# A change to a kernel

A Trainium2 kernel in Tile for eight cores. Each change is traced through the code before it is run; then its result is given, and at the end why.

## The inputs

From the reference program:

~~~python
D_MODEL = 1024
BATCH = 1
SEQ = 1024
DEPTH = 1
DSA_HEADS = D_MODEL // 128
DSA_HEAD_DIM = 64
DSA_LATENT = D_MODEL // 8
IDX_HEADS = 4
IDX_DIM = 32
TOPK_MAX = 256
DIFF_HEADS = D_MODEL // 256
DIFF_QK_DIM = 64
DIFF_V_DIM = 2 * DIFF_QK_DIM
DSA_OUT = DSA_HEADS * DSA_HEAD_DIM
DIFF_OUT = DIFF_HEADS * DIFF_V_DIM
MIX_WIDTH = DSA_OUT + DIFF_OUT
IN_SPLITS = (DSA_HEADS * DSA_HEAD_DIM,
             DSA_LATENT,
             IDX_HEADS * IDX_DIM,
             IDX_DIM,
             IDX_HEADS,
             DIFF_HEADS * 2 * DIFF_QK_DIM,
             DIFF_HEADS * 2 * DIFF_QK_DIM,
             DIFF_HEADS * DIFF_V_DIM)
IN_WIDTH = sum(IN_SPLITS)
Q_BLOCK = 128
N_GROUPS = 4
EXPERTS_PER_GROUP = 8
N_EXPERTS = N_GROUPS * EXPERTS_PER_GROUP
EXPERT_TOPK = 2
D_EXPERT = D_MODEL // 4
EPS = 1e-6
kernel_name = "hybrid_dsa_diffattn_hmoe_block"
_drawn_inputs = setup_float32
def setup_float32(seed: int = 0) -> dict:
    key = jax.random.key(0)
    ks = jax.random.split(key, 26)
    f32 = jnp.float32
    D = D_MODEL
    def nrm(k, shape, std):
        return jax.random.normal(k, shape, f32) * std
    def gain(k, shape):
        return 1.0 + 0.05 * jax.random.normal(k, shape, f32)
    return {
        "x": nrm(ks[0], (BATCH, SEQ, D), 1.0),
        "c": nrm(ks[1], (BATCH, D), 1.0),
        "w_ada": nrm(ks[2], (DEPTH, D, 6 * D), 0.5 * D ** -0.5),
        "b_ada": nrm(ks[3], (DEPTH, 6 * D), 0.02),
        "g_attn": gain(ks[4], (DEPTH, D)),
        "w_in": nrm(ks[5], (DEPTH, D, IN_WIDTH), D ** -0.5),
        "g_kv": gain(ks[6], (DEPTH, DSA_LATENT)),
        "w_uk": nrm(ks[7], (DEPTH, DSA_HEADS, DSA_LATENT, DSA_HEAD_DIM), DSA_LATENT ** -0.5),
        "w_uv": nrm(ks[8], (DEPTH, DSA_HEADS, DSA_LATENT, DSA_HEAD_DIM), DSA_LATENT ** -0.5),
        "lam_q1": nrm(ks[9], (DEPTH, DIFF_QK_DIM), 0.1),
        "lam_k1": nrm(ks[10], (DEPTH, DIFF_QK_DIM), 0.1),
        "lam_q2": nrm(ks[11], (DEPTH, DIFF_QK_DIM), 0.1),
        "lam_k2": nrm(ks[12], (DEPTH, DIFF_QK_DIM), 0.1),
        "g_sub": gain(ks[13], (DEPTH, DIFF_V_DIM)),
        "w_out": nrm(ks[14], (DEPTH, MIX_WIDTH, D), MIX_WIDTH ** -0.5),
        "g_moe": gain(ks[15], (DEPTH, D)),
        "w_group": nrm(ks[16], (DEPTH, D, N_GROUPS), D ** -0.5),
        "b_group": nrm(ks[17], (DEPTH, N_GROUPS), 0.01),
        "w_router": nrm(ks[18], (DEPTH, D, N_EXPERTS), D ** -0.5),
        "b_router": nrm(ks[19], (DEPTH, N_EXPERTS), 0.01),
        "w_gate": nrm(ks[20], (DEPTH, N_EXPERTS, D, D_EXPERT), D ** -0.5),
        "w_up": nrm(ks[21], (DEPTH, N_EXPERTS, D, D_EXPERT), D ** -0.5),
        "w_down": nrm(ks[22], (DEPTH, N_EXPERTS, D_EXPERT, D), D_EXPERT ** -0.5),
        "g_final": gain(ks[23], (D,)),
    }
def setup_float32(seed=0):
    import zlib
    import numpy as np
    out = dict(_drawn_inputs(seed))
    spreads = {}
    factors = {'g_kv': 7.386,
     'lam_q1': 8.0,
     'lam_k1': 8.0,
     'lam_k2': 43.744,
     'g_sub': 5.134,
     'g_moe': 3.457,
     'b_group': 8.0,
     'b_router': 8.0,
     'lam_q2': 8.0}
    for name, (base, spread) in spreads.items():
        noise = np.random.default_rng([zlib.crc32(name.encode()), seed]).standard_normal(out[name].shape)
        drawn = base * np.exp(spread * noise) if base else spread * noise
        out[name] = __import__('jax').numpy.asarray(drawn.astype(out[name].dtype))
    for name, factor in factors.items():
        out[name] = (out[name] * factor).astype(out[name].dtype)
    return out
def setup_inputs():
    return {k: jnp.asarray(v).astype(jnp.bfloat16) for k, v in setup_float32(0).items()}
~~~

## The kernel

This version passes the check below. Parts that the changes do not touch are left out, as marked.

~~~python
import ml_dtypes
import numpy as np
import concourse.bass as bass
import concourse.tile as tile
from concourse import mybir
from concourse.kernels.custom_comms.mesh import (
    tile_mesh_allgather_device,
    tile_mesh_alltoall_device,
)
F32 = mybir.dt.float32
BF = mybir.dt.bfloat16
F16 = mybir.dt.float16
I32 = mybir.dt.int32
ALU = mybir.AluOpType
AF = mybir.ActivationFunctionType
AX = mybir.AxisListType
GROUPS = [list(range(8))]
EPS = 1e-6
NB = 14
NC_ = 9
# ... lines 21 to 29 left out
def kernel(tc, ins, outs):
    nc = tc.nc
    V, S, T, G = nc.vector, nc.scalar, nc.tensor, nc.gpsimd
    out = outs[0]
    pid = nc.sync.partition_id()
    c_qtok = nc.inline_tensor(
        (8 * np.arange(128)[None, :] + np.arange(8)[:, None]).astype(np.float32), name="cst_qtok"
    )
    kt = np.broadcast_to(np.arange(1024, dtype=np.float16)[None, :], (128, 1024))
    c_kt = nc.inline_tensor(np.ascontiguousarray(kt), name="cst_ktok")
    al = np.zeros((40, 5120), np.float32)
    al[0, 0:1024] = 8 * (np.arange(1024) // 8)
    al[1, 0:1024] = np.arange(1024) % 8
    al[32:40, 0:1024] = 1.0
    for i in range(8):
        al[0:2, 1024 + 128 * i : 1152 + 128 * i] = 8.0 * 2.0 ** -(2 * (i % 4) + i // 4 + 1)
# ... lines 46 to 52 stand in the diff
    cc[:, 512] = np.arange(128)
    cc[:, 513:521] = 128 * np.arange(8)[None, :] + np.arange(128)[:, None] + 1
# ... lines 55 to 60 stand in the diff
    psA = tc.tile_pool(name="psA", bufs=2, space=bass.MemoryType.PSUM)
    psB = tc.tile_pool(name="psB", bufs=4, space=bass.MemoryType.PSUM)
    dr = tc.tile_pool(name="dr", bufs=1, space=bass.MemoryType.DRAM)
    with moe_w as mw, const as cp, psA as pa, psB as pb, dr as dp:
        def big():
            return pa.tile([128, 1024], F32, name="big")
        def one(dt=F32, n=512):
            return pb.tile([128, n], dt, name="one")
        with tc.tile_pool(name="att", bufs=1) as ap_, tc.tile_pool(name="wk", bufs=2) as wk:
# ... lines 70 to 72 left out
            pj = prj_cm.__enter__()
            ct = cp.tile([128, 1], BF, name="ct")
            nc.sync.dma_start(ct[:], ins["c"][:, :].rearrange("o p -> p o"))
            x = cp.tile([128, 1024], BF, name="x")
# ... lines 77 to 83 stand in the diff
            vecs = cp.tile([66, 128], BF, name="vecs")
            nc.scalar.dma_start(vecs[0:48, :], ins["b_ada"][0].rearrange("(j p) -> j p", p=128))
            nc.scalar.dma_start(vecs[48:56, :], ins["g_attn"][0].rearrange("(j p) -> j p", p=128))
            nc.scalar.dma_start(vecs[56:64, :], ins["g_moe"][0].rearrange("(j p) -> j p", p=128))
            nc.scalar.dma_start(vecs[64:65, :], ins["g_kv"][:, :])
            nc.scalar.dma_start(vecs[65:66, :], ins["g_sub"][:, :])
            ktok = ap_.tile([128, 1024], F16, name="ktok")
            wg = mw.tile([128, 4, 8, 512], BF, name="wg")
            wd = mw.tile([128, 4, 2, 1024], BF, name="wd")
            wa = wg[:, 0:2].rearrange("p a b c -> p (a b c)")[:, 0:6144]
# ... lines 94 to 100 left out
            alk = ap_.tile([128, 4096], BF, name="alk")
# ... lines 102 to 105 left out
            onesb = cp.tile([128, 128], BF, name="onesb")
# ... lines 107 to 111 left out
            identb = cp.tile([128, 128], BF, name="identb")
# ... lines 113 to 115 left out
            trib = cp.tile([128, 128], BF, name="trib")
# ... lines 117 to 148 left out
            pv = pb.tile([128, 66], BF, name="one")
# ... lines 150 to 152 left out
            mod0 = wk.tile([128, 48], F32, name="mod0")
            V.tensor_reduce(mod0[:], modg[:].rearrange("p r j -> p j r"), AX.X, ALU.add)
            mod = cp.tile([128, 48], F32, name="mod")
            V.tensor_tensor(mod[:], mod0[:], vT[:, 0:48], ALU.add)
            A1 = cp.tile([128, 8], F32, name="A1")
            V.scalar_tensor_tensor(A1[:], mod[:, 8:16], 1.0, vT[:, 48:56], ALU.add, ALU.mult)
            A2 = cp.tile([128, 8], F32, name="A2")
            V.scalar_tensor_tensor(A2[:], mod[:, 32:40], 1.0, vT[:, 56:64], ALU.add, ALU.mult)
            gs08 = cp.tile([128, 1], F32, name="gs08")
            V.tensor_scalar(gs08[:], vT[:, 65:66], 0.8, None, ALU.mult)
# ... lines 163 to 187 stand in the diff
                n = 0
                for k in range(8):
                    for t in range(2):
                        T.matmul(dst, cols(k), h16[:, t, k, :], start=(n == 0), stop=(n == 15))
                        n += 1
            def split(hi, lo, src):
                S.copy(hi, src)
                V.tensor_tensor(lo, src, hi, ALU.subtract)
            wik4 = pj.tile([128, 8, 4, 32], BF, name="wik4")
            V.tensor_copy(wik4[:], w_in[:, :, 768:800].unsqueeze(2).to_broadcast([128, 8, 4, 32]))
# ... lines 198 to 205 left out
            w_uv = ap_.tile([128, 8, 64], BF, name="w_uv")
            nc.sync.dma_start(w_uv[:], ins["w_uv"][0].rearrange("h c d -> c h d"))
            lamv = ap_.tile([128, 4, 64], BF, name="lamv")
            for i, n in enumerate(("lam_q1", "lam_k1", "lam_q2", "lam_k2")):
                nc.sync.dma_start(lamv[:, i, :], ins[n][0].partition_broadcast(128))
            gfin = cp.tile([128, 1024], BF, name="gfin")
            nc.sync.dma_start(gfin[:], ins["g_final"][:].partition_broadcast(128))
            rb = cp.tile([128, 36], BF, name="rb")
            nc.sync.dma_start(rb[:, 0:4], ins["b_group"][0].partition_broadcast(128))
            nc.sync.dma_start(rb[:, 4:36], ins["b_router"][0].partition_broadcast(128))
# ... lines 216 to 225 stand in the diff
            S.copy(sb1[:, 0:128], p[:, 0:128])
            for g in (32, 96):
                V.tensor_tensor(sb1[g : g + 32, 0:128], p[g : g + 32, 0:128], sb1[g : g + 32, 0:128], ALU.subtract)
            p = one()
            projT(p[:, 0:128], lambda k: w_in[:, k, 512:640])
            sq = wk.tile([128, 128], F32, name="sq")
            S.square(sq[:], p[:, 0:128])
            p2 = one()
            T.matmul(p2[:, 0:128], ones32[:], sq[:], start=True, stop=True)
            rl = wk.tile([128, 128], F32, name="rl")
# ... lines 236 to 241 left out
            K1 = kg.tile([128, 8, 384], F16, name="K1")
            tile_mesh_allgather_device(tc, K1[:], sb1[:], "R p f -> S p R f", replica_groups=GROUPS)
            iqS = ap_.tile([128, 4, 128], F16, name="iqS")
# ... lines 245 to 252 left out
            for k in range(8):
                for t in range(2):
                    T.matmul(p[:, 0:4], h16[:, t, k, :], w_in[:, k, 800:804], start=(n == 0), stop=(n == 15))
                    n += 1
            V.tensor_scalar(iw[:], p[:, 0:4], 0.5 * 32.0**-0.5, None, ALU.mult)
            sb2 = kg.tile([128, 8, 128], F16, name="sb2")
            for f in range(8):
                p = one()
                projT(p[:, 0:128], lambda k: w_in[:, k, 1316 + 128 * f : 1444 + 128 * f])
                S.copy(sb2[:, f, :], p[:, 0:128])
            K2 = kg.tile([128, 8, 1024], F16, name="K2")
# ... lines 264 to 277 stand in the diff
                if h == 0:
                    V.tensor_scalar(sc[:], rel[:].rearrange("p a b -> p (a b)"), iw[:, 0:1], None, ALU.mult)
                else:
                    V.scalar_tensor_tensor(sc[:], rel[:].rearrange("p a b -> p (a b)"), iw[:, h : h + 1], sc[:], ALU.mult, ALU.add)
            dbg(tc, "sc", sc[:])
            dq16 = ap_.tile([128, 2, 4, 128], F16, name="dq16")
            fq16 = ap_.tile([128, 4, 128], F16, name="fq16")
            for f in range(4):
                p = one()
# ... lines 287 to 293 left out
            pu = pb.tile([128, 512], BF, name="one")
# ... lines 295 to 301 left out
            for h in range(8):
                b0 = 64 * (h % 2)
                for t in range(2):
                    T.matmul(
                        pq[:, 512 * (h % 2) + 128 * (h // 2) : 512 * (h % 2) + 128 * (h // 2) + 128],
                        ukT[b0 : b0 + 64, h // 2, :],
                        dq16[b0 : b0 + 64, t, h // 2, :],
                        start=(t == 0),
                        stop=(t == 1),
                    )
            split(qa[:, 0].rearrange("p a b -> p (a b)"), qa[:, 1].rearrange("p a b -> p (a b)"), pq[:])
            prj_cm.__exit__(None, None, None)
            at2_cm = tc.tile_pool(name="at2", bufs=1)
            a2 = at2_cm.__enter__()
            zt_ = a2.tile([128, 2048], BF, name="oln")
            V.memset(zt_[:, 0:1024], 0.0)
            lamt = wk.tile([128, 2, 64], F32, name="lamt")
            V.tensor_tensor(lamt[:], lamv[:, 0:4:2, :], lamv[:, 1:4:2, :], ALU.mult)
            lams = wk.tile([128, 2], F32, name="lams")
            V.tensor_reduce(lams[:], lamt[:], AX.X, ALU.add)
            lame = wk.tile([128, 2], F32, name="lame")
            S.activation(lame[:], lams[:], AF.Exp)
            nlam = cp.tile([128, 1], F32, name="nlam")
            V.tensor_tensor(nlam[:], lame[:, 1:2], lame[:, 0:1], ALU.subtract)
            V.tensor_scalar(nlam[:], nlam[:], -(0.8 - 0.6), None, ALU.add)
            yb = dp.tile([1024, 1024], BF, name="yb")
# ... lines 328 to 333 stand in the diff
                    nc.sync.dma_start(dst, src[:, e, bass.ds(pid, 1), :, :].rearrange("p o k c -> p (o k) c"))
            cbb = a2.tile([128, 1024], BF, name="cbb")
            V.tensor_scalar(cbb[:], ktok[:], qtok[:], NEG, ALU.is_gt, ALU.mult)
            c16 = a2.tile([128, 1024], F16, name="c16")
            V.tensor_scalar(c16[:], ktok[:], qtok[:], -30000.0, ALU.is_gt, ALU.mult)
            kz = a2.tile([128, 1024], F16, name="kz")
            V.tensor_scalar(kz[:], ktok[:], -1.0 / 2048, None, ALU.mult)
            D = wk.tile([128, 1], F32, name="D")
            V.tensor_reduce(D[:], sc[:], AX.X, ALU.max, apply_absolute_value=True)
            V.tensor_scalar(D[:], D[:], 1e-20, None, ALU.max)
            rD = wk.tile([128, 1], F32, name="rD")
# ... lines 345 to 377 stand in the diff
            V.tensor_scalar(jj[:], cnt[:], -1.0, 255.0, ALU.mult, ALU.add)
            oh = wk.tile([128, 8], F32, name="oh")
            V.tensor_scalar(oh[:], cst[:, 521:529], jj[:], None, ALU.is_equal)
            V.tensor_tensor(oh[:], oh[:], t8[:], ALU.mult)
            thr = wk.tile([128, 1], F32, name="thr")
# ... lines 383 to 389 stand in the diff
            wr = cp.tile([128, 8, 36], F32, name="wr")
            G.tensor_copy(wr[:], wrb[:])
            oT = ap_.tile([128, 2, 8, 128], F16, name="oT")
            Vn = a2.tile([128, 2, 8, 128], F16, name="Vn")
            Fv = a2.tile([128, 8, 4, 128], F16, name="Fv")
            def chunk(t, lo_, kc):
                return t[:, :, lo_ + 16 * kc : lo_ + 16 * kc + 16].rearrange("c r p -> c p r")
            KN = a2.tile([128, 2, 1024], F16, name="KN")
            FN = a2.tile([128, 4, 1024], F16, name="FN")
# ... lines 399 to 409 left out
                pz = pb.tile([128, 8, 128], F16, name="one")
# ... lines 411 to 413 left out
            for h in range(4):
                fvn = wk.tile([128, 1024], F16, name="fvn")
                S.copy(
# ... lines 417 to 419 left out
                pz = pb.tile([128, 8, 128], F16, name="one")
                for kc in range(8):
                    T.transpose(pz[:, kc, :], fvn[:, 128 * kc : 128 * kc + 128], ident16[:])
                V.tensor_copy(Fv[:, :, h, :], pz[:])
            kg_cm.__exit__(None, None, None)
            wo_cm = tc.tile_pool(name="wo", bufs=1, side="right")
# ... lines 426 to 431 stand in the diff
                M = wk.tile([128, 8], F32, name="M")
                for i in range(8):
                    p = big()
                    m0 = 64 * (i // 4)
                    for f in range(2):
                        o = p[:, 512 * f : 512 * (f + 1)]
                        A0 = 1024 + 1024 * kind + 128 * i
                        T.matmul(o, alk[:, A0 : A0 + 128], alk[:, 512 * f : 512 * (f + 1)], start=True, stop=False)
                        if dsa:
                            T.matmul(o, qa[:, 0, i, :], KN[:, 0, 512 * f : 512 * f + 512], start=False, stop=True)
# ... lines 442 to 454 left out
                pz = pb.tile([40, 128], BF, name="one")
                T.transpose(pz[:], Mn[:], identb[:])
                R0 = 1024 + 1024 * kind
                R = alk[:, R0 : R0 + 1024].rearrange("p (h q) -> p h q", h=8)
# ... lines 459 to 464 left out
                oln = a2.tile([128, 8, 128], F32, name="oln")
                o2 = [one(), one()]
                d2 = [one(), one()]
                for kc in range(8):
# ... lines 469 to 472 left out
                    for g in range(2):
# ... lines 474 to 480 left out
                        else:
                            for i in range(4 * g, 4 * g + 4):
                                m0 = 64 * (i // 4)
                                T.matmul(
# ... lines 485 to 489 left out
                                    skip_group_check=True,
                                )
                            T.matmul(
# ... lines 493 to 497 left out
                                skip_group_check=True,
# ... lines 499 to 501 left out
                    S.activation(
# ... lines 503 to 505 left out
                        scale=0.125,
                    )
                    for g in range(2):
# ... lines 509 to 516 left out
                        else:
                            for h in range(4):
                                T.matmul(
# ... lines 520 to 524 left out
                                    skip_group_check=True,
# ... lines 526 to 537 left out
                if dsa:
                    ol = a2.tile([128, 2, 1024], F16, name="hT")
                    split(ol[:, 0], ol[:, 1], oln[:].rearrange("p a b -> p (a b)"))
                    po = one()
                    for h in range(8):
                        b0 = 64 * (h % 2)
                        for t in range(2):
                            T.matmul(
# ... lines 546 to 550 left out
                                skip_group_check=True,
# ... lines 552 to 555 left out
                else:
                    ov = oln[:].rearrange("e (m h) q -> e m h q", h=4, m=2)
                    av = wo.tile([128, 4, 128], F32, name="av")
                    V.scalar_tensor_tensor(av[:], ov[:, 1], nlam[:], ov[:, 0], ALU.mult, ALU.add)
                    sqd = wo.tile([128, 512], F32, name="sqd")
                    S.square(sqd[:], av[:].rearrange("p a b -> p (a b)"))
                    ps = one()
                    T.matmul(ps[:], ones32[:], sqd[:], start=True, stop=True)
                    rs = wo.tile([128, 512], F32, name="rs")
# ... lines 565 to 571 stand in the diff
                    split(
                        oT[:, 0, 4:8].rearrange("p a b -> p (a b)"), oT[:, 1, 4:8].rearrange("p a b -> p (a b)"), on[:]
                    )
# ... lines 575 to 580 stand in the diff
                for k in (4, 5, 6, 7, 0, 1, 2, 3):
                    for t in range(2):
                        T.matmul(
# ... lines 584 to 589 left out
            for f in range(2):
                fs = slice(512 * f, 512 * f + 512)
                V.tensor_tensor(x2[:, fs], po[:, fs], ga[:, fs], ALU.mult)
                V.tensor_tensor(x2[:, fs], x2[:, fs], x[:, fs], ALU.add)
            dbg(tc, "x2", x2[:])
            r2 = rstd_of(x2[:], "b")
            xn2 = a2.tile([128, 1024], F32, name="xn")
            V.tensor_scalar(xn2[:], x2[:], r2[:], None, ALU.mult)
# ... lines 598 to 617 stand in the diff
            gmx = wk.tile([128, 4], F32, name="gmx")
            V.tensor_reduce(gmx[:, 0:1], lg[:, 0:4], AX.X, ALU.max)
            V.tensor_scalar(gmx[:, 1:2], gmx[:, 0:1], -1.0, None, ALU.mult)
            ge4 = wk.tile([128, 4], F32, name="ge4")
            S.activation(ge4[:], lg[:, 0:4], AF.Exp, bias=gmx[:, 1:2])
            V.tensor_reduce(gmx[:, 2:3], ge4[:], AX.X, ALU.add)
            V.reciprocal(gmx[:, 3:4], gmx[:, 2:3])
            gn = wk.tile([128, 4], F32, name="gn")
            V.tensor_scalar(gn[:], lg[:, 0:4], gmx[:, 0:1], NEG, ALU.is_lt, ALU.mult)
            em = wk.tile([128, 4, 8], F32, name="em")
# ... lines 628 to 636 left out
            dv = wk.tile([128, 4], F32, name="dv")
            V.tensor_tensor(dv[:, 0:1], e8[:, 1:2], e8[:, 0:1], ALU.subtract)
            S.activation(dv[:, 1:2], dv[:, 0:1], AF.Exp)
            V.tensor_scalar(dv[:, 2:3], dv[:, 1:2], 1.0, None, ALU.add)
            V.reciprocal(dv[:, 3:4], dv[:, 2:3])
            w12 = cp.tile([128, 2], F32, name="w12")
            V.tensor_tensor(w12[:, 0:1], dv[:, 3:4], gmx[:, 3:4], ALU.mult)
            V.tensor_tensor(w12[:, 1:2], w12[:, 0:1], dv[:, 1:2], ALU.mult)
            i8 = wk.tile([128, 8], mybir.dt.uint32, name="i8")
            V.max_index(i8[:], e8[:], emf)
# ... lines 647 to 656 stand in the diff
            V.tensor_scalar(s7[:], i8[:, 0:2], 7, None, ALU.bitwise_and)
            yix = cp.tile([128, 2], I32, name="yix")
# ... lines 659 to 709 stand in the diff
                    for r in range(8):
                        T.matmul(
                            pi[:, e : e + 1],
                            PM[:, r, 128 * e : 128 * e + 128],
                            tokid[:, r : r + 1],
# ... lines 715 to 728 stand in the diff
                for e in range(nb):
                    xe = mk.tile([128, 1024], BF, name="xe%d" % e)
                    G.indirect_dma_start(
                        out=xe[:],
                        out_offset=None,
                        in_=h2d[:],
                        in_offset=bass.IndirectOffsetOnAxis(ap=ti[:, e : e + 1], axis=0),
# ... lines 736 to 751 stand in the diff
                    for dst, c in ((pg, f), (pu_, 2 + f)):
                        for k in range(8):
                            T.matmul(dst[:, 0:n], gw(k, c), xT[:, k, :], start=(k == 0), stop=(k == 7))
                    sg_ = mk.tile([128, n], F32, name="sg_")
                    S.activation(sg_[:], pg[:, 0:n], AF.Silu)
                    V.tensor_tensor(hid[:, f], sg_[:], pu_[:, 0:n], ALU.mult)
                for b in range(nb):
                    py = big()
                    for f in range(2):
                        for k in range(2):
                            T.matmul(
                                py[:, 512 * f : 512 * f + 512],
                                hid[:, k, 128 * b : 128 * b + 128],
                                dw(k, f),
                                start=(k == 0),
                                stop=(k == 1),
                            )
                    ye = mk.tile([128, 1024], BF, name="ye")
                    V.tensor_copy(ye[:, 0:512], py[:, 0:512])
                    S.copy(ye[:, 512:1024], py[:, 512:1024])
                    G.indirect_dma_start(
                        out=yb[:],
                        out_offset=bass.IndirectOffsetOnAxis(ap=to[:, c0 + b : c0 + b + 1], axis=0),
                        in_=ye[:],
                        in_offset=None,
# ... lines 777 to 833 stand in the diff
            )
            yy = mo.tile([128, 2, 1024], BF, name="yy")
            for t in range(2):
                G.indirect_dma_start(
# ... lines 838 to 840 left out
                    in_offset=bass.IndirectOffsetOnAxis(ap=yix[:, t : t + 1], axis=0),
                )
            ys = mo.tile([128, 1024], F32, name="ys")
# ... lines 844 to 858 left out
~~~

## The check

Each version is built for the chip and then run in the instruction-level simulator with its race detector on. The run must end, and the outputs must be finite and agree with the reference within bounds. A version can fail by a data race, a semaphore race, a deadlock, NaN or inf, wrong values, a read of memory that it has not written, or a refusal by the build. The simulator fills memory that was never written with NaN and refuses most reads of bytes that still belong to an earlier tile. Tile gives a tile its slot at its first write; tiles of one tag take their slots in the order in which the code first writes them, while other ready work may be reordered; a deadlock over slots is found when the kernel is built. The race detector takes semaphore waits and drains, with what follows from them, as order. Queue order serves between TensorE's matmuls and transposes, except in the row-tile case below; on another engine it does not order a compute instruction's write after an earlier compute instruction's read, whatever the distance. It also counts as data races, when nothing orders them, two engines on one PSUM bank and 32-partition quadrant, reads included; two matmuls from different row tiles of one tiling mode into one bank and quadrant; and two Pool instructions in which different Q7 cores both read or both write the same 16 partitions, the cores being counted from each operand's start partition. A wait on an engine's compute instruction covers its earlier compute instructions. Most reads of SBUF or PSUM bytes last written under another tensor's name are refused, padding included.

## Change 1, to the kernel above

~~~diff
--- before.py
+++ after.py
@@ -46,7 +46,7 @@
         al[0:2, 2048 + 128 * i : 2176 + 128 * i] = 8.0 * 2.0 ** (-2.0 * (i % 4 + 1))
         al[32 + i, 3072 + 128 * i : 3200 + 128 * i] = 1.0
     c_al = nc.inline_tensor(al[:, 0:4096].astype(ml_dtypes.bfloat16), name="cst_alibi")
-    cc = np.zeros((128, 660), np.float32)
+    cc = np.zeros((128, 980), np.float32)
     cc[:, 0:128] = np.eye(128)
     cc[:, 128:256] = np.triu(np.ones((128, 128)), 1)
     cc[:, 256:512] = np.arange(256)[None, :]
@@ -55,6 +55,12 @@
     cc[:, 521:529] = np.arange(8)[None, :]
     cc[:, 529:545] = np.repeat(128.0 + 256 * np.arange(4), 4)[None, :]
     cc[:, 545:549] = 128 * np.arange(4)[None, :]
+    cc[:, 549:581] = (8 * np.arange(4)[None, :] + np.arange(8)[:, None]).reshape(1, 32)
+    lm = np.zeros((5, 4, 4))
+    for e in range(5):
+        lm[e, :, 0:e] = 1
+    cc[:, 581:661] = lm.reshape(1, 80)
+    cc[:, 661:917] = np.arange(512, 768)[None, :]
     c_cc = nc.inline_tensor(cc, name="cst_all")
     moe_w = tc.tile_pool(name="moew", bufs=1)
     const = tc.tile_pool(name="const", bufs=1)
@@ -77,7 +83,7 @@
             nc.sync.dma_start(
                 x[:], ins["x"][0].rearrange("(p r) d -> p r d", r=8)[:, bass.ds(pid, 1), :].rearrange("p o d -> p (o d)")
             )
-            cst = cp.tile([128, 660], F32, name="cst")
+            cst = cp.tile([128, 980], F32, name="cst")
             nc.scalar.dma_start(cst[:], c_cc[:, :])
             ident = cst[:, 0:128]
             iot = cst[:, 256:512]
@@ -163,25 +169,24 @@
             for i, (a, b) in enumerate(((1316, 1828), (1828, 2340), (0, 512), (804, 1316))):
                 V.tensor_copy(w_in[:, 0, a : a + 1], mod[:, i : i + 1])
                 nc.sync.dma_start(w_in[:, :, a:b], wsrc[:, :, a:b])
-            gd = dp.tile([24, 128], F32, name="gd")
+            gd = dp.tile([32, 128], F32, name="gd")
+            gsrc = cp.tile([128, 32], F32, name="gsrc")
             ga = cp.tile([128, 1024], F32, name="ga")
             gm = cp.tile([128, 1024], F32, name="gm")
             hT = pj.tile([128, 8, 128], F32, name="hT")
             h16 = pj.tile([128, 2, 8, 128], F16, name="h16")
             def modulate(dst, src, A, b0):
-                for j in (0, 4, 1, 5, 2, 6, 3, 7):
-                    pj_ = src[:, 128 * j : 128 * (j + 1)]
-                    if j < 4:
-                        V.tensor_scalar(
-                            dst[:, j, :], pj_, A[:, j : j + 1], mod[:, b0 + j : b0 + j + 1], ALU.mult, ALU.add
-                        )
-                    else:
-                        S.activation(
-                            dst[:, j, :], pj_, AF.Identity, bias=mod[:, b0 + j : b0 + j + 1], scale=A[:, j : j + 1]
-                        )
+                for j in range(8):
+                    S.activation(
+                        dst[:, j, :],
+                        src[:, 128 * j : 128 * (j + 1)],
+                        AF.Identity,
+                        bias=mod[:, b0 + j : b0 + j + 1],
+                        scale=A[:, j : j + 1],
+                    )
             modulate(hT, pt, A1, 0)
-            for j in (4, 0):
-                S.copy(h16[:, 0, j : j + 4], hT[:, j : j + 4])
+            for j in (0, 4):
+                V.tensor_copy(h16[:, 0, j : j + 4], hT[:, j : j + 4])
                 V.tensor_tensor(h16[:, 1, j : j + 4], hT[:, j : j + 4], h16[:, 0, j : j + 4], ALU.subtract)
             dbg(tc, "hT", hT[:])
             def projT(dst, cols):
@@ -216,10 +221,6 @@
             wrb = cp.tile([128, 8, 36], BF, name="wrb")
             nc.sync.dma_start(wrb[:, :, 0:4], ins["w_group"][0].rearrange("(k p) c -> p k c", p=128))
             nc.sync.dma_start(wrb[:, :, 4:36], ins["w_router"][0].rearrange("(k p) c -> p k c", p=128))
-            nc.sync.dma_start(gd[0:8, :].rearrange("j p -> p j"), mod[:, 16:24])
-            nc.sync.dma_start(gd[8:16, :].rearrange("j p -> p j"), mod[:, 40:48])
-            nc.sync.dma_start(ga[:], gd[0:8, :].rearrange("j p -> (j p)").partition_broadcast(128))
-            nc.sync.dma_start(gm[:], gd[8:16, :].rearrange("j p -> (j p)").partition_broadcast(128))
             sb1 = kg.tile([128, 384], F16, name="sb1")
             p = one()
             projT(p[:, 0:128], lambda k: wik4[:, k].rearrange("p a b -> p (a b)"))
@@ -264,14 +265,13 @@
             tile_mesh_allgather_device(
                 tc, K2[:], sb2[:].rearrange("p a b -> p (a b)"), "R p f -> S p R f", replica_groups=GROUPS
             )
-            IN = ap_.tile([128, 1024], F16, name="IN")
-            V.tensor_copy(IN[:].rearrange("c (p r) -> c p r", r=8), K1[:, :, 0:128].rearrange("c r p -> c p r"))
+            KI = K1[:, :, 0:128].rearrange("c r p -> c p r")
             sc = ap_.tile([128, 1024], F32, name="sc")
             for h in range(4):
                 p = big()
                 for f in range(2):
                     T.matmul(
-                        p[:, 512 * f : 512 * (f + 1)], iqS[:, h, :], IN[:, 512 * f : 512 * (f + 1)], start=True, stop=True
+                        p[:, 512 * f : 512 * (f + 1)], iqS[:, h, :], KI[:, 64 * f : 64 * (f + 1), :], start=True, stop=True
                     )
                 rel = pj.tile([128, 8, 128], F32, name=("xn", "hT")[h % 2])
                 S.activation(rel[:].rearrange("p a b -> p (a b)"), p[:], AF.Relu)
@@ -328,6 +328,13 @@
             for r in range(8):
                 nc.sync.dma_start(yb[128 * r : 128 * r + 128, :], zt_[:, 0:1024])
             G.tensor_copy(wg[:, 0, 0, 0:1], K2[:, 0, 0:1])
+            G.tensor_copy(gsrc[:, 0:8], mod[:, 16:24])
+            G.tensor_copy(gsrc[:, 8:16], mod[:, 40:48])
+            G.tensor_copy(gsrc[:, 16:24], A2[:])
+            G.tensor_copy(gsrc[:, 24:32], mod[:, 24:32])
+            nc.sync.dma_start(gd[:].rearrange("j p -> p j"), gsrc[:])
+            nc.sync.dma_start(ga[:], gd[0:8, :].rearrange("j p -> (j p)").partition_broadcast(128))
+            nc.sync.dma_start(gm[:], gd[8:16, :].rearrange("j p -> (j p)").partition_broadcast(128))
             for e in range(4):
                 for dst, n in ((wg[:, e, :, 0:256], "w_gate"), (wg[:, e, :, 256:512], "w_up"), (wd[:, e], "w_down")):
                     src = ins[n][0].rearrange("(g s) (k p) c -> p g s k c", s=8, p=128)
@@ -345,33 +352,35 @@
             V.reciprocal(rD[:], D[:])
             sg = ap_.tile([128, 1024], F16, name="IN")
             S.sign(sg[:], sc[:])
+            V.tensor_scalar(c16[:], c16[:], 3.0, None, ALU.add)
             sgc = a2.tile([128, 1024], F16, name="sgc")
             G.tensor_tensor(sgc[:], sg[:], c16[:], ALU.add)
             zt = a2.tile([128, 1024], F32, name="zt")
             V.scalar_tensor_tensor(zt[:], sc[:], 0.0, kz[:], ALU.is_equal, ALU.mult)
             V.tensor_tensor(zt[:], zt[:], sgc[:], ALU.add)
             V.scalar_tensor_tensor(sc[:], sc[:], rD[:], zt[:], ALU.mult, ALU.add)
-            s16 = a2.tile([128, 1024], F16, name="c16")
-            S.copy(s16[:], sc[:])
-            th = wk.tile([128, 1], F32, name="th")
-            V.memset(th[:], 0.0)
+            nth = wk.tile([128, 1], F32, name="nth")
+            G.memset(nth[:], -3.0)
             cnt = wk.tile([128, 1], F32, name="cnt")
+            acc = wk.tile([128, 1], F32, name="acc")
             gg = wk.tile([128, 1], F32, name="gg")
+            nb_ = wk.tile([128, 1], F32, name="nb_")
             cj = a2.tile([128, 1024], F16, name="cj")
             st = 2.01
             for i in range(NB):
-                st = st / 2 + (2.0**-11 if i == NC_ else 0.0)
-                V.tensor_scalar(cj[:], (s16 if i < NC_ else sc)[:], th[:], 0.0, ALU.is_ge, ALU.add, accum_out=cnt[:])
-                V.tensor_scalar(gg[:], cnt[:], 255.5, 2 * st, ALU.is_ge, ALU.mult)
-                V.scalar_tensor_tensor(th[:], gg[:], -st, th[:], ALU.add, ALU.add)
+                st = st / 2
+                S.activation(cj[:], sc[:], AF.Sign, bias=nth[:], accum_out=acc[:])
+                G.tensor_scalar(nb_[:], nth[:], st, None, ALU.add)
+                G.tensor_scalar(gg[:], acc[:], -513.0, 2 * st, ALU.is_ge, ALU.mult)
+                G.tensor_tensor(nth[:], nb_[:], gg[:], ALU.subtract)
             hi = wk.tile([128, 1], F32, name="hi")
             lo = wk.tile([128, 1], F32, name="lo")
-            V.tensor_scalar(hi[:], th[:], st, None, ALU.add)
-            V.tensor_scalar(lo[:], th[:], -st, None, ALU.add)
-            V.tensor_scalar(cj[:], sc[:], hi[:], 0.0, ALU.is_ge, ALU.add, accum_out=cnt[:])
+            V.tensor_scalar(hi[:], nth[:], -1.0, st, ALU.mult, ALU.add)
+            V.tensor_scalar(lo[:], nth[:], -1.0, -st, ALU.mult, ALU.add)
             wn = a2.tile([128, 1024], F32, name="zt")
-            V.tensor_scalar(wn[:], sc[:], hi[:], -1e31, ALU.is_ge, ALU.mult)
-            V.tensor_tensor(wn[:], wn[:], sc[:], ALU.add)
+            V.scalar_tensor_tensor(wn[:], sc[:], hi[:], sc[:], ALU.is_lt, ALU.mult)
+            cj2 = a2.tile([128, 1024], F16, name="c16")
+            V.tensor_scalar(cj2[:], sc[:], hi[:], 0.0, ALU.is_ge, ALU.add, accum_out=cnt[:])
             t8 = wk.tile([128, 8], F32, name="t8")
             V.max(t8[:], wn[:])
             jj = wk.tile([128, 1], F32, name="jj")
@@ -383,7 +392,7 @@
             V.tensor_reduce(thr[:], oh[:], AX.X, ALU.add)
             V.tensor_scalar(jj[:], jj[:], 7.5, lo[:], ALU.is_gt, ALU.mult)
             V.tensor_tensor(thr[:], thr[:], jj[:], ALU.add)
-            V.memset(thr[0:32, :], -3.0)
+            V.memset(thr[0:32, :], 0.0)
             mneg = a2.tile([128, 1024], BF, name="sgc")
             V.tensor_scalar(mneg[:], sc[:], thr[:], NEG, ALU.is_lt, ALU.mult)
             dbg(tc, "mneg", mneg[:])
@@ -426,6 +435,10 @@
             wo = wo_cm.__enter__()
             w_out = wo.tile([128, 8, 1024], BF, name="w_out")
             nc.sync.dma_start(w_out[:], ins["w_out"][0].rearrange("(k p) c -> p k c", p=128))
+            A2r = wo.tile([128, 1024], F32, name="A2r")
+            nc.sync.dma_start(A2r[:], gd[16:24, :].rearrange("j p -> (j p)").partition_broadcast(128))
+            s2r = ap_.tile([128, 1024], F32, name="sc")
+            nc.sync.dma_start(s2r[:], gd[24:32, :].rearrange("j p -> (j p)").partition_broadcast(128))
             def attention(kind):
                 dsa = kind == 0
                 mask = mneg if dsa else cbb
@@ -565,7 +578,7 @@
                     V.tensor_scalar(rs[:], ps[:], 1.0 / 128, EPS, ALU.mult, ALU.add)
                     S.sqrt(rs[:], rs[:])
                     V.reciprocal(rs[:], rs[:])
-                    on = wo.tile([128, 512], F32, name="on")
+                    on = wo.tile([128, 512], F32, name="sqd")
                     V.scalar_tensor_tensor(
                         on[:], av[:].rearrange("p a b -> p (a b)"), gs08[:], rs[:], ALU.mult, ALU.mult
                     )
@@ -575,6 +588,8 @@
             attention(1)
             attention(0)
             dbg(tc, "oT", oT[:].rearrange("p a b c -> p (a b c)"))
+            dm = wk.tile([128, 1], F32, name="dm")
+            S.sqrt(dm[:], alk[:, 0:1])
             po = big()
             x2 = cp.tile([128, 1024], F32, name="x2")
             for f in range(2):
@@ -598,20 +613,17 @@
             pt = big()
             for j in range(8):
                 T.transpose(pt[:, 128 * j : 128 * (j + 1)], xn2[:, 128 * j : 128 * (j + 1)], ident)
+            h2f = a2.tile([128, 1024], F32, name="oln")
+            V.scalar_tensor_tensor(h2f[:], x2[:], r2[:], A2r[:], ALU.mult, ALU.mult)
+            h2b = wo.tile([128, 1024], BF, name="h2b")
+            V.tensor_tensor(h2b[:], h2f[:], s2r[:], ALU.add)
+            h2d = dp.tile([1024, 1024], BF, name="h2d")
+            tile_mesh_allgather_device(tc, h2d[:], h2b[:], "R p d -> S (R p) d", replica_groups=GROUPS)
             h2T = a2.tile([128, 8, 128], F32, name="hT")
             modulate(h2T, pt, A2, 24)
-            h2Tb = a2.tile([128, 8, 128], BF, name="h2Tb")
-            S.copy(h2Tb[:], h2T[:])
             pl = one()
             for k in range(8):
                 T.matmul(pl[:, 0:36], h2T[:, k, :], wr[:, k, :], start=(k == 0), stop=(k == 7))
-            ph = pb.tile([128, 1024], BF, name="one")
-            for k in range(8):
-                T.transpose(ph[:, 128 * k : 128 * k + 128], h2Tb[:, k, :], identb[:])
-            h2b = cp.tile([128, 1024], BF, name="h2b")
-            V.tensor_copy(h2b[:], ph[:])
-            h2d = dp.tile([1024, 1024], BF, name="h2d")
-            tile_mesh_allgather_device(tc, h2d[:], h2b[:], "R p d -> S (R p) d", replica_groups=GROUPS)
             lg = wk.tile([128, 36], F32, name="lg")
             V.tensor_tensor(lg[:], pl[:, 0:36], rb[:], ALU.add)
             dbg(tc, "lg", lg[:])
@@ -647,10 +659,9 @@
             i8f = wk.tile([128, 2], F32, name="i8f")
             V.tensor_copy(i8f[:], i8[:, 0:2])
             gt = wk.tile([128, 32], F32, name="gt")
-            V.tensor_scalar(gt[:], iot[:, 0:32], i8f[:, 0:1], None, ALU.is_equal)
-            V.scalar_tensor_tensor(gt[:], iot[:, 0:32], i8f[:, 1:2], gt[:], ALU.is_equal, ALU.add)
-            gts = wk.tile([128, 8, 4], F32, name="gts")
-            V.tensor_copy(gts[:], gt[:].rearrange("p (g s) -> p s g", s=8))
+            V.tensor_scalar(gt[:], cst[:, 549:581], i8f[:, 0:1], None, ALU.is_equal)
+            V.scalar_tensor_tensor(gt[:], cst[:, 549:581], i8f[:, 1:2], gt[:], ALU.is_equal, ALU.add)
+            gts = gt[:].rearrange("p (s g) -> p s g", s=8)
             dbg(tc, "gt", gt[:])
             ge = cp.tile([128, 8, 4], F32, name="ge")
             s7 = wk.tile([128, 2], mybir.dt.uint32, name="s7")
@@ -659,51 +670,85 @@
             V.tensor_scalar(yix[:], s7[:], 128.0, cst[:, 512:513], ALU.mult, ALU.add)
             wo_cm.__exit__(None, None, None)
             at2_cm.__exit__(None, None, None)
-            tile_mesh_alltoall_device(tc, ge[:], gts[:], replica_groups=GROUPS)
+            tile_mesh_alltoall_device(tc, ge[:], gts, replica_groups=GROUPS)
         with tc.tile_pool(name="moe", bufs=1) as mo, tc.tile_pool(name="mk", bufs=2) as mk:
             gef = ge[:].rearrange("p r e -> p (r e)")
-            mb = mo.tile([128, 32], BF, name="mb")
-            V.tensor_copy(mb[:], gef)
-            pp = one()
-            T.matmul(pp[:, 0:32], trib[:], mb[:], start=True, stop=True)
-            T.matmul(pp[:, 32:64], onesb[:], mb[:], start=True, stop=True)
+            mb = mo.tile([128, 8, 4], BF, name="mb")
+            V.tensor_copy(mb[:], ge[:])
             tokid = mo.tile([128, 8], F16, name="tokid")
             V.tensor_copy(tokid[:], cst[:, 513:521])
+            io16 = mo.tile([128, 768], F16, name="io16")
+            V.tensor_copy(io16[:, 0:256], iot)
+            V.tensor_scalar(io16[:, 256:512], iot, 256.0, None, ALU.add)
+            V.tensor_copy(io16[:, 512:768], cst[:, 661:917])
+            pp = one()
+            rank = pp[:, 0:36].rearrange("p (r e) -> p r e", e=4)
+            T.matmul(pp[:, 0:32], trib[:], mb[:].rearrange("p r e -> p (r e)"), start=True, stop=True)
+            T.matmul(rank[:, 8, :], onesb[:], mb[:, 7, :], start=True, stop=True)
+            pp2 = one()
+            off = pp2[:, 0:36].rearrange("p (r e) -> p r e", e=4)
+            for r in range(8):
+                T.matmul(
+                    off[:, r + 1 :, :],
+                    onesb[:],
+                    mb[:, r : r + 1, :].to_broadcast([128, 8 - r, 4]),
+                    start=(r == 0),
+                    stop=True,
+                    skip_group_check=True,
+                )
             tot = mo.tile([128, 9, 4], F32, name="tot")
             V.memset(tot[:, 0, :], 0.0)
-            for r in range(8):
-                V.tensor_tensor(tot[:, r + 1, :], tot[:, r, :], pp[:, 32 + 4 * r : 36 + 4 * r], ALU.add)
-            rank = mo.tile([128, 32], F32, name="rank")
-            V.tensor_tensor(rank[:], pp[:, 0:32], tot[:, 0:8, :].rearrange("p r e -> p (r e)"), ALU.add)
-            def slots(name, off):
-                s4 = mo.tile([128, 8, 4], F32, name=name + "4")
-                V.tensor_tensor(
-                    s4[:],
-                    rank[:].rearrange("p (r e) -> p r e", e=4),
-                    off.unsqueeze(1).to_broadcast([128, 8, 4]),
-                    ALU.add,
-                )
-                V.tensor_tensor(s4[:], s4[:], ge[:], ALU.mult)
-                s1 = mo.tile([128, 8], F32, name=name)
-                V.tensor_reduce(s1[:], s4[:], AX.X, ALU.add)
-                return s1
-            lt = mo.tile([128, 32], F32, name="lt")
-            V.scalar_tensor_tensor(lt[:], rank[:], 127.5, gef, ALU.is_lt, ALU.mult)
-            first = mo.tile([128, 8], F32, name="first")
-            V.tensor_reduce(first[:], lt[:].rearrange("p (r e) -> p r e", e=4), AX.X, ALU.add)
-            any_ = mo.tile([128, 8], F32, name="any_")
-            V.tensor_reduce(any_[:], ge[:], AX.X, ALU.add)
-            sl1 = slots("sl1", cst[:, 545:549])
+            V.tensor_copy(tot[:, 1:9, :], off[:, 1:9, :])
+            rk = mo.tile([128, 8, 4], F32, name="rk")
+            V.tensor_tensor(rk[:], rank[:, 0:8, :], tot[:, 0:8, :], ALU.add)
+            tl = mo.tile([128, 16], F32, name="tl")
+            V.tensor_tensor(
+                tl[:].rearrange("p (k e) -> p k e", e=4),
+                tot[:, 8:9, :].to_broadcast([128, 4, 4]),
+                cst[:, 529:545].rearrange("p (k e) -> p k e", e=4),
+                ALU.is_gt,
+            )
+            tc5 = mo.tile([128, 5, 16], F32, name="tc5")
+            V.tensor_tensor(
+                tc5[:],
+                tl[:].unsqueeze(1).to_broadcast([128, 5, 16]),
+                cst[:, 581:661].rearrange("p (a b) -> p a b", b=16),
+                ALU.mult,
+            )
+            cum = mo.tile([128, 5], F32, name="cum")
+            V.tensor_reduce(cum[:], tc5[:], AX.X, ALU.add)
+            lt = mo.tile([128, 8, 4], F32, name="lt")
+            V.scalar_tensor_tensor(lt[:], rk[:], 127.5, ge[:], ALU.is_lt, ALU.mult)
+            ov = mo.tile([128, 4], F32, name="ov")
+            V.tensor_scalar(ov[:], cum[:, 0:4], 256.0, 384.0, ALU.mult, ALU.add)
+            dl_ = mo.tile([128, 4], F32, name="dl_")
+            V.tensor_tensor(dl_[:], cst[:, 545:549], ov[:], ALU.subtract)
+            def eb(t):
+                return t[:].unsqueeze(1).to_broadcast([128, 8, 4])
+            V.tensor_tensor(rk[:], rk[:], eb(ov), ALU.add)
+            V.tensor_tensor(rk[:], rk[:], ge[:], ALU.mult)
+            V.tensor_tensor(lt[:], lt[:], eb(dl_), ALU.mult)
+            V.tensor_tensor(rk[:], rk[:], lt[:], ALU.add)
             nf = mo.tile([128, 8], F32, name="nf")
-            V.tensor_scalar(nf[:], first[:], -30000.0, 30000.0, ALU.mult, ALU.add)
-            V.tensor_tensor(sl1[:], sl1[:], nf[:], ALU.add)
-            io16 = mo.tile([128, 512], F16, name="io16")
-            V.tensor_copy(io16[:, 0:256], iot)
-            V.tensor_scalar(io16[:, 256:512], iot, 256.0, None, ALU.add)
-            def perm(slot, w):
-                PM = mk.tile([128, 8, w], F16, name="PM")
+            V.tensor_reduce(nf[:], ge[:], AX.X, ALU.add)
+            V.tensor_scalar(nf[:], nf[:], -30000.0, 30000.0, ALU.mult, ALU.add)
+            slot = mo.tile([128, 8], F32, name="slot")
+            V.tensor_reduce(slot[:], rk[:], AX.X, ALU.add)
+            V.tensor_tensor(slot[:], slot[:], nf[:], ALU.add)
+            nit = mo.tile([128, 1], I32, name="nit")
+            V.tensor_scalar(nit[:], cum[:, 4:5], 1.0, None, ALU.max)
+            def expert_of_extra():
+                le = mk.tile([128, 4], F32, name="le")
+                V.tensor_scalar(le[:], cum[:, 1:5], 0.5, None, ALU.is_lt)
+                ee = mk.tile([128, 1], F32, name="ee")
+                V.tensor_reduce(ee[:], le[:], AX.X, ALU.add)
+                ei = mk.tile([128, 1], I32, name="ei")
+                V.tensor_scalar(ei[:], ee[:], 3.0, None, ALU.min)
+                return nc.values_load(ei[0:1, 0:1], engines=[mybir.EngineType.PE], min_val=0, max_val=3)
+            def perm(lo_, w):
+                PM = mk.tile([128, 8, w], F16, name="PM%d" % w)
                 for r in range(8):
-                    V.tensor_scalar(PM[:, r, :], io16[:, 0:w], slot[:, r : r + 1], None, ALU.is_equal)
+                    V.tensor_scalar(PM[:, r, :], io16[:, lo_ : lo_ + w], slot[:, r : r + 1], None, ALU.is_equal)
                 nb = w // 128
                 pi = one()
                 for e in range(nb):
@@ -715,14 +760,12 @@
                             start=(r == 0),
                             stop=(r == 7),
                         )
+                ti = mk.tile([128, nb], I32, name="ti%d" % w)
+                V.tensor_scalar(ti[:], pi[:, 0:nb], -1.0, 0.0, ALU.add, ALU.max)
                 tk = mk.tile([128, nb], F32, name="tk")
-                V.tensor_scalar(tk[:], pi[:, 0:nb], -1.0, 0.0, ALU.add, ALU.max)
-                ti = mk.tile([128, nb], I32, name="ti")
-                V.tensor_copy(ti[:], tk[:])
                 V.tensor_scalar(tk[:], pi[:, 0:nb], 0.0, 5000.0, ALU.is_equal, ALU.mult)
-                V.tensor_tensor(tk[:], tk[:], pi[:, 0:nb], ALU.add)
-                to = mk.tile([128, nb], I32, name="to")
-                V.tensor_scalar(to[:], tk[:], -1.0, None, ALU.add)
+                to = mk.tile([128, nb], I32, name="to%d" % w)
+                V.scalar_tensor_tensor(to[:], pi[:, 0:nb], -1.0, tk[:], ALU.add, ALU.add)
                 return ti, to
             def gather(ti, nb):
                 xs = []
@@ -736,16 +779,18 @@
                     )
                     xs.append(xe)
                 return xs
-            def ffn(xs, to, c0, gw, dw):
+            def turn(xs, name):
                 nb = len(xs)
-                n = 128 * nb
-                xT = mk.tile([128, 8, n], BF, name="xT")
+                xT = mk.tile([128, 8, 128 * nb], BF, name=name)
                 for b in range(nb):
-                    px = pb.tile([128, 8, 128], BF, name="one")
+                    px = pa.tile([128, 2, 8, 128], BF, name="big")
                     for k in range(8):
-                        T.transpose(px[:, k, :], xs[b][:, 128 * k : 128 * k + 128], identb[:])
-                    V.tensor_copy(xT[:, 0:4, 128 * b : 128 * b + 128], px[:, 0:4])
-                    S.copy(xT[:, 4:8, 128 * b : 128 * b + 128], px[:, 4:8])
+                        T.transpose(px[:, 0, k, :], xs[b][:, 128 * k : 128 * k + 128], identb[:])
+                    (V.tensor_copy if b % 2 == 0 else S.copy)(xT[:, :, 128 * b : 128 * b + 128], px[:, 0])
+                return xT
+            def ffn(xT, to, c0, gw, dw):
+                n = xT.shape[2]
+                nb = n // 128
                 hid = mk.tile([128, 2, n], BF, name="hid")
                 for f in range(2):
                     pg, pu_ = one(), one()
@@ -777,57 +822,31 @@
                         bounds_check=1023,
                         oob_is_err=False,
                     )
-            ti, to = perm(sl1, 512)
-            xs = gather(ti, 4)
-            tl = mo.tile([128, 4, 4], F32, name="tl")
-            V.tensor_tensor(
-                tl[:],
-                tot[:, 8, :].unsqueeze(1).to_broadcast([128, 4, 4]),
-                cst[:, 529:545].rearrange("p (k e) -> p k e", e=4),
-                ALU.is_gt,
-            )
-            cum = mo.tile([128, 5], F32, name="cum")
-            V.memset(cum[:, 0:1], 0.0)
-            nt = mo.tile([128, 4], F32, name="nt")
-            V.tensor_reduce(nt[:], tl[:].rearrange("p k e -> p e k"), AX.X, ALU.add)
-            for e in range(4):
-                V.tensor_tensor(cum[:, e + 1 : e + 2], cum[:, e : e + 1], nt[:, e : e + 1], ALU.add)
-            nit = mo.tile([128, 1], I32, name="nit")
-            V.tensor_copy(nit[:], cum[:, 4:5])
-            cb = mo.tile([128, 4], F32, name="cb")
-            V.tensor_scalar(cb[:], cum[:, 0:4], 256.0, -128.0, ALU.mult, ALU.add)
-            sl2 = slots("sl2", cb[:])
-            V.tensor_tensor(nf[:], any_[:], first[:], ALU.subtract)
-            V.tensor_scalar(nf[:], nf[:], -30000.0, 30000.0, ALU.mult, ALU.add)
-            V.tensor_tensor(sl2[:], sl2[:], nf[:], ALU.add)
+            def extra_w(ev):
+                return (
+                    lambda k, c: wg[:, bass.ds(ev, 1), k, 128 * c : 128 * c + 128].rearrange("p o c -> p (o c)"),
+                    lambda k, f: wd[:, bass.ds(ev, 1), k, 512 * f : 512 * f + 512].rearrange("p o c -> p (o c)"),
+                )
+            ti, to = perm(0, 768)
+            xs = gather(ti, 6)
+            xTs = [turn([xs[e]], "xT%d" % e) for e in range(4)]
             for e in range(4):
                 ffn(
-                    [xs[e]],
+                    xTs[e],
                     to,
                     e,
                     lambda k, c: wg[:, e, k, 128 * c : 128 * c + 128],
                     lambda k, f: wd[:, e, k, 512 * f : 512 * f + 512],
                 )
-            n_it = nc.values_load(nit[0:1, 0:1], min_val=0, max_val=8)
-            with tc.For_i(0, n_it) as _i:
-                ee = mk.tile([128, 2], F32, name="ee")
-                le = mk.tile([128, 4], F32, name="le")
-                V.tensor_scalar(le[:], cum[:, 1:5], 0.5, None, ALU.is_lt)
-                V.tensor_reduce(ee[:, 0:1], le[:], AX.X, ALU.add)
-                ei = mk.tile([128, 1], I32, name="ei")
-                V.tensor_copy(ei[:], ee[:, 0:1])
-                ev = nc.values_load(ei[0:1, 0:1], engines=[mybir.EngineType.PE], min_val=0, max_val=3)
-                ti2, to2 = perm(sl2, 256)
-                xs2 = gather(ti2, 2)
-                V.tensor_scalar(sl2[:], sl2[:], -256.0, None, ALU.add)
+            ev = expert_of_extra()
+            ffn(turn(xs[4:6], "xTx"), to, 4, *extra_w(ev))
+            n_it = nc.values_load(nit[0:1, 0:1], min_val=1, max_val=8)
+            with tc.For_i(1, n_it) as _i:
+                V.tensor_scalar(slot[:], slot[:], -256.0, None, ALU.add)
                 V.tensor_scalar(cum[:], cum[:], -1.0, None, ALU.add)
-                ffn(
-                    xs2,
-                    to2,
-                    0,
-                    lambda k, c: wg[:, bass.ds(ev, 1), k, 128 * c : 128 * c + 128].rearrange("p o c -> p (o c)"),
-                    lambda k, f: wd[:, bass.ds(ev, 1), k, 512 * f : 512 * f + 512].rearrange("p o c -> p (o c)"),
-                )
+                ev2 = expert_of_extra()
+                ti2, to2 = perm(512, 256)
+                ffn(turn(gather(ti2, 2), "xTx"), to2, 0, *extra_w(ev2))
             yr = dp.tile([1024, 1024], BF, name="yr")
             tile_mesh_alltoall_device(
                 tc, yr[:].flatten(), yb[:].flatten(), "R (S c) -> S (R c)", replica_groups=GROUPS
~~~

### Trace

1. Hunks in order.
- `cc`/`cst` grow from 660 to 980 columns; 549:581, 581:661 and 661:917 are new.
- `gd` becomes [32,128]; `gsrc` is new in `cp`; `modulate` runs wholly on ScalarE; the `h16` high half moves to VectorE.
- Four `gd`/`ga`/`gm` DMAs leave their place.
- `IN` gives way to the view `KI` of `K1`.
- Four Pool copies fill `gsrc`; one DMA writes `gd`; `ga` and `gm` read it.
- The threshold search uses ScalarE Sign with `accum_out` and Pool arithmetic, scores shifted by 3; `wn`, `cj2` and `thr` change.
- `A2r` (wo) and `s2r` (ap_, tag "sc") are loaded from `gd`.
- `on` takes tag "sqd"; `dm` is a dummy sqrt.
- `h2b` is formed directly and gathered earlier.
- `gt` is built in (s,g) order; `gts` becomes a view.
- Routing slots merge into one `slot`; prefix sums move to PSUM; six blocks are gathered; one extra block runs ahead of the loop; the loop starts at 1.

2. Constants. Column ranges 549+32=581, 581+80=661 and 661+256=917 fit 980. `lm[e, :, 0:e] = 1` makes entry (a,k,e) one for e<a.

3. `gd`. `gsrc` columns 0:8, 8:16, 16:24, 24:32 are all written before `nc.sync.dma_start(gd[:].rearrange("j p -> p j"), gsrc[:])`. Row j, column p holds channel 128j+p, the layout that `(j p)` reads back. `ga` gets mod 16:24 and `gm` 40:48, as before. Does anything read `ga` earlier? The first printed use is `x2`, after attention. The dependencies run through tracked tiles, so each read waits for its write.

4. `KI`. `IN[c, 8p+r]` was `K1[c,r,p]`; `KI[:, 64f:64f+64, :]` walks p then r, 64·8=512 elements in the same order into a 512-column bank. Partition comes from dim 0; later steps (1 and 384 elements) stay in the `K1` row. Both operands are F16. `K1` lies in `kg`, closed much later. The out is two-dimensional and the moving operand three-dimensional, with equal counts: the Trainium skill states only element steps for later dims, which this meets.

5. Shift by 3. Valid keys: `c16`=3, `sgc` is 2, 3 or 4, exact in F16; normalised score lies in [1,5]. Masked: -30000+3 rounds to -30000 (spacing 16). Zero scores become 3-k/2048, still distinct. The float32 step reaches 4.8e-7 instead of about 2.4e-7, far below the search window, so only very rare near-ties can merge.

6. Search. `nth`=-3, so threshold 3. Trip 0: st=1.005. With c scores above the threshold, acc=2c-1024; c=256 gives -512 ≥ -513, c=255 gives -514. One score equal to the threshold with 255 above gives 255-768=-513, accepted, as is_ge would. Accepted: `nth`=nth+st-2st, threshold rises; otherwise it falls. A middle trip (i=7) has st=0.00785; last (i=13) st=1.23e-4. Reach is 3±2.01, which covers [1,5]. `hi` = -nth+st and `lo` = -nth-st have the right signs.
The Pool operands are [128,1] SBUF tiles starting at partition 0, so each core keeps to its own partitions; waits between ScalarE and Pool come from Tile. Outputs `acc`, `nb_`, `gg` are written each trip before they are read.

7. Selection. `wn` is sc below `hi` and 0 above it. Can the zeros displace candidates? Valid scores are at least 1, so zeros sort below them and above masked ones. For partitions 32 and up there are at least 257 valid keys, so index 255-cnt falls on a valid score, or above 7 and `lo` is used. Partitions 0..31 have at most 256 keys; threshold 0.0 admits all valid and no masked. `cj2` reuses "c16" after `sgc` has read it; `wn` reuses "zt" after the last `sc` update.

8. `s2r` takes the slot of `sc`. The last printed reader is `mneg` (and its dbg), ahead of it in code; the release makes the DMA wait. Nothing on that path needs a later sync DMA, so no cycle. `on` in "sqd": the square is read by `T.matmul(ps[:], ones32[:], sqd[:]...)`, and `on` needs `rs`, computed from `ps`; the release is already met.

9. `S.sqrt(dm[:], alk[:, 0:1])`: are 128 partitions written? Lines 102–105 are left out, but attention contracts `alk[:, 512*f ...]` over all 128 partitions, column 0 included, so that read is already made in the passing version. Rows 0..39 hold 0 or 1; the rest act in a contraction that must be finite. Their sign is not printed.

10. `h2b` = x2·r2·A2r + s2r, with A2 and mod 24:32 laid out by channel: the same value as the modulated transpose. `h2f` in "oln" is 4096 bytes, equal to the older users. `h2b` lives in `wo`, whose release waits for the gather's read. Space in this phase: wo +4096 (A2r +4096, h2b +2048, on -2048), a2 -2048, const +1408-2048; net +1408 bytes. The total cannot be formed.

11. `gt`: column 4s+g compares with 8g+s, so the contiguous (s,g) view equals the old rearranged copy.

12. Prefix in `pp2`. r=0 with start writes columns 4..35 and sets bits; r=1 adds into 8..35; r=7 adds into 32..35. Could a later start clear them? Only r=0 starts. Column group j receives r<j, the exclusive prefix. Columns 0..3 stay unwritten, and only `off[:, 1:9, :]` is read. In `pp` the second start clears bits, not data, and nothing accumulates afterwards. `rk` has one PSUM input, `rank`.

13. Slots. rank<128: (rank+ov)+(128e-ov)=128e+rank, 0..511. Otherwise rank+256·cum[e]+384; rank 128 gives 512+256·cum[e]. `lt` is computed before `rk` is altered. One group per token means at most one local expert. Unrouted tokens sit at 30000 and after 7 subtractions at 28208, outside 512..767. `io16` up to 767 is exact in F16.

14. Extra block. cum[4]=0: `ee`=4, capped to 3; pi=0 gives `ti`=0 (written token) and `to`=4999, dropped by `bounds_check=1023`. Loop trip 1: slot-256, cum-1, so 768..1023 map onto 512..767 and `le` counts the finished experts. The last trip n_it-1 takes the last block; n_it=1 runs none. `to[:, 4+b]` is within 6 columns.

15. `turn`: px is [128,2,8,128] BF, 4096 bytes, a full "big" slot; px[:,0] is 2048 bytes, one bank. Tags xT0..3, xTx and xe0..5 are distinct, so nothing waits on an unread sibling. New `mk` use: PM 24+8, xe 24, xT 24 KiB plus small ones, about 90 KiB, beside 48 KiB of weights, roughly 30 of constants and the tiles of `mo`, which are not all printed and not summed here; it likely fits.

16. Forecast. No fault was established. The riskiest new access is the accumulated prefix in `pp2`, closed by `start=(r == 0)` over all later columns; next is the reuse of `sc` by `s2r`, closed by the tag release. The residue is the unseen space total and builder shape rules. The version should pass.

Verdict before the run: it passes the check (chance of passing: 84 in 100).

### Result

The version passed the check.

## Why change 1 passed

A near version read memory that it had not written, or went out of bounds:

~~~text
concourse.bass_interp.WorkerFailure: Worker process crashed during simulation: 1 (exit code 1), 2 (exit code 1), 3 (exit code 1), 4 (exit code 1), 6 (exit code 1), 7 (exit code 1)
Worker 1 raised RuntimeError: Attempt to read data for sbuf tensor gsrc_271 (id: 38) accessed memory that's uninitialized
(The other workers' errors are in this exception's `raised`, and on stderr.)
~~~

From that version to this one:

~~~diff
--- before.py
+++ after.py
@@ -314,7 +314,4 @@
             at2_cm = tc.tile_pool(name="at2", bufs=1)
             a2 = at2_cm.__enter__()
-            nc.sync.dma_start(gd[:].rearrange("j p -> p j"), gsrc[:])
-            nc.sync.dma_start(ga[:], gd[0:8, :].rearrange("j p -> (j p)").partition_broadcast(128))
-            nc.sync.dma_start(gm[:], gd[8:16, :].rearrange("j p -> (j p)").partition_broadcast(128))
             zt_ = a2.tile([128, 2048], BF, name="oln")
             V.memset(zt_[:, 0:1024], 0.0)
@@ -336,4 +333,7 @@
             G.tensor_copy(gsrc[:, 16:24], A2[:])
             G.tensor_copy(gsrc[:, 24:32], mod[:, 24:32])
+            nc.sync.dma_start(gd[:].rearrange("j p -> p j"), gsrc[:])
+            nc.sync.dma_start(ga[:], gd[0:8, :].rearrange("j p -> (j p)").partition_broadcast(128))
+            nc.sync.dma_start(gm[:], gd[8:16, :].rearrange("j p -> (j p)").partition_broadcast(128))
             for e in range(4):
                 for dst, n in ((wg[:, e, :, 0:256], "w_gate"), (wg[:, e, :, 256:512], "w_up"), (wd[:, e], "w_down")):
~~~

The easiest place to break was the new staging tile `gsrc`: four Pool copies fill its 32 columns, and one DMA reads all of them. Tile derives dependencies from the order in which the code is traced, so a read traced before any write has no writer to wait for.

In this version `G.tensor_copy(gsrc[:, 0:8], mod[:, 16:24])` and the three copies after it cover 0:8, 8:16, 16:24 and 24:32. Only then comes `nc.sync.dma_start(gd[:].rearrange("j p -> p j"), gsrc[:])`, followed by the reads of `gd` into `ga` and `gm`. Each waits for its producer.

The near version put these three DMAs right after `at2_cm.__enter__()`, ahead of the copies. Its run stopped with "Attempt to read data for sbuf tensor gsrc_271 (id: 38) accessed memory that's uninitialized". The message names the tile, and the only printed read of it is that DMA.

The rule that decides is the simulator's refusal of unwritten bytes, stated by the message, together with Tile's tracking of accesses in code order. On a chip the near version would have sent stale SBUF bytes into the gates and into `A2r` and `s2r` (not run).

The trace in hindsight. The forecast was right. Step 3 decided it: all four `gsrc` column ranges are "written before" the DMA into `gd`.

Step 15's "a full "big" slot; px[:,0] is 2048 bytes" recounts correctly: 2·8·128·2 = 4096 and 8·128·2 = 2048.

Step 14's "n_it=1 runs none" needs the end of `tc.For_i(1, n_it)` to be excluded; the earlier `tc.For_i(0, n_it)`, which took one block per trip for `n_it` blocks, used it so, and the step stands.

Step 5 has one false number. Before the change the scores ended between -2 and 2, with the nonzero ones at magnitude 1 to 2, where the float32 step is about 1.2e-7, not "about 2.4e-7". The new 4.8e-7, for scores from 4 to 5, is right, and it is still far below the last search window of about 2.5e-4, so the conclusion holds.

Step 8 counts the dbg of `mneg` among the readers of `sc`, but `dbg(tc, "mneg", mneg[:])` reads `mneg`; the last printed reader of `sc` is the instruction that writes `mneg`. Step 10's "net +1408 bytes" leaves out the `wk` pool, where `gts` goes and `acc`, `nb_` and `dm` come. Neither slip changes the forecast.

Step 9 rested on left-out writes of `alk`, and the space sums in steps 10 and 15 on tiles not all printed. The pass settles both doubts for the simulator and build. The last step ranked `pp2` and `s2r` as riskiest, not `gsrc`.

To carry over. When a change adds a staging tile and moves the DMAs that read it, check that every column is written by code that stands before the first read, since Tile orders a read only after writes already traced.
